# A change to a kernel

A Trainium2 kernel in Tile. Each change is traced through the code before it is run; then its result is given, and at the end why.

## The inputs

From the reference program:

~~~python
D_MODEL = 1024
BATCH = 1
SEQ = 2048
DEPTH = 1
CHUNK = 64
N_MIXERS = 2
CONV_WIDTH = 3
N_HEADS = 16
HEAD_DIM = D_MODEL // N_HEADS
LEFT_CHUNKS = 8
BAND = (LEFT_CHUNKS + 1) * CHUNK
MAX_REL_DIST = 256
N_REL = 2 * MAX_REL_DIST + 1
D_FF = (((8 * D_MODEL + 2) // 3 + 255) // 256) * 256
N_CONV_LAYERS = (DEPTH + N_MIXERS - 1) // N_MIXERS
N_ATTN_LAYERS = DEPTH // N_MIXERS
N_ADA = 6
RMS_EPS = 1e-6
NEG_INF = -1e30
kernel_name = "hybrid_conv_chunkattn_sandwich_adaln"
_drawn_inputs = setup_inputs
def setup_inputs(seed: int = 0) -> dict:
    key = jax.random.key(seed)
    ks = jax.random.split(key, 14)
    f32 = jnp.float32
    sd = D_MODEL ** -0.5
    x = jax.random.normal(ks[0], (BATCH, SEQ, D_MODEL), f32)
    c = jax.random.normal(ks[1], (BATCH, D_MODEL), f32)
    ada_w = jax.random.normal(ks[2], (DEPTH, D_MODEL, N_ADA * D_MODEL), f32) * (0.5 * sd)
    ada_b = jax.random.normal(ks[3], (DEPTH, N_ADA * D_MODEL), f32) * 0.02
    norm_gains = 1.0 + 0.02 * jax.random.normal(ks[4], (DEPTH, 4, D_MODEL), f32)
    conv_w_in = jax.random.normal(ks[5], (N_CONV_LAYERS, D_MODEL, 3 * D_MODEL), f32) * sd
    conv_w = jax.random.normal(ks[6], (N_CONV_LAYERS, CONV_WIDTH, D_MODEL), f32) * (CONV_WIDTH ** -0.5)
    conv_w_out = jax.random.normal(ks[7], (N_CONV_LAYERS, D_MODEL, D_MODEL), f32) * sd
    attn_w_qkv = jax.random.normal(ks[8], (N_ATTN_LAYERS, D_MODEL, 3 * D_MODEL), f32) * sd
    attn_rel_bias = jax.random.normal(ks[9], (N_ATTN_LAYERS, N_HEADS, N_REL), f32) * 0.1
    attn_w_out = jax.random.normal(ks[10], (N_ATTN_LAYERS, D_MODEL, D_MODEL), f32) * sd
    ffn_w_gate_up = jax.random.normal(ks[11], (DEPTH, D_MODEL, 2 * D_FF), f32) * sd
    ffn_w_down = jax.random.normal(ks[12], (DEPTH, D_FF, D_MODEL), f32) * (D_FF ** -0.5)
    return {"x": x, "c": c, "ada_w": ada_w, "ada_b": ada_b, "norm_gains": norm_gains,
            "conv_w_in": conv_w_in, "conv_w": conv_w, "conv_w_out": conv_w_out,
            "attn_w_qkv": attn_w_qkv, "attn_rel_bias": attn_rel_bias, "attn_w_out": attn_w_out,
            "ffn_w_gate_up": ffn_w_gate_up, "ffn_w_down": ffn_w_down}
def setup_inputs(seed=0):
    import zlib
    import numpy as np
    out = dict(_drawn_inputs(seed))
    spreads = {}
    factors = {'norm_gains': 3.769}
    for name, (base, spread) in spreads.items():
        noise = np.random.default_rng([zlib.crc32(name.encode()), seed]).standard_normal(out[name].shape)
        drawn = base * np.exp(spread * noise) if base else spread * noise
        out[name] = __import__('jax').numpy.asarray(drawn.astype(out[name].dtype))
    for name, factor in factors.items():
        out[name] = (out[name] * factor).astype(out[name].dtype)
    return out
~~~

## The kernel

This version passes the check below. Parts that the changes do not touch are left out, as marked.

~~~python
from contextlib import ExitStack
from functools import partial
import numpy as np
import concourse.bass as bass
import concourse.tile as tile
from concourse import mybir
from concourse._compat import with_exitstack
F32 = mybir.dt.float32
F32R = mybir.dt.float32r
AF = mybir.ActivationFunctionType
ALU = mybir.AluOpType
P = 128
D = 1024
T = 2048
FF = 2816
KD = D // P
NF = FF // P
FH = NF // 2
EPS = 1e-6
CH = 512
NU = 2
SUBS = ((0, 4), (4, 4), (8, 3))
LEAD = 3
WHOLE, BLOCKS, SUMS, HIGH, LOW = 5, 9, 7, 5, 4
NBIG, NWP, NRAW, NTMP, NRB = 16, 7, 13, 9, 2
VB, VG, VW, VC = 0, 48, 80, 104
FEATURES = {"P1": "A11", "P2": "A12", "P3": "S4", "P4": "A22", "P5": "S1", "P6": "S2", "P7": "S3"}
LEAD_TURN = ("P1", "P2", "P7", "P6", "P5", "P3", "P4")
STEP_TURN = ("P1", "P2", "P6", "P5", "P3", "P7", "P4")
# ... lines 30 to 44 left out
):
    nc = tc.nc
    class Engine:
        def __init__(self, engine):
            self.engine = engine
        def __getattr__(self, op):
            f = getattr(self.engine, op)
            def emit(*args, **kwargs):
                return tc.keep_in_program_order(f(*args, **kwargs))
            return emit
    V, A, PE, G, SP = map(Engine, (nc.vector, nc.scalar, nc.tensor, nc.gpsimd, nc.sync))
    const = ctx.enter_context(tc.tile_pool(name="const", bufs=1))
    sb = ctx.enter_context(tc.tile_pool(name="sb", bufs=1))
    dram = ctx.enter_context(tc.tile_pool(name="dram", bufs=1, space=bass.MemoryType.DRAM))
    ps = ctx.enter_context(tc.tile_pool(name="ps", bufs=1, space=bass.MemoryType.PSUM))
    def big(name, dt=F32):
        return sb.tile([P, 4, CH], dt, tag="big", bufs=NBIG, name=name)
    def raw(name):
        return sb.tile([P, CH], F32, tag="raw", bufs=NRAW, name=name)
    def pair(name):
        return sb.tile([P, 2, CH], F32, tag="wp", bufs=NWP, name=name)
    def tmp(name):
        return sb.tile([P, CH + 2], F32, tag="tmp", bufs=NTMP, name=name)
    def small(n, name):
        return sb.tile([P, n], F32, tag="small", bufs=16, name=name)
    def bank(name):
        return ps.tile([P, CH], F32, tag="mm", bufs=8, name=name)
    now = [0]
    waiting = []
    def later(slots, f):
        waiting.append((now[0] + slots, len(waiting), f))
    def run(gen):
        def step():
            n = next(gen, None)
            if n is not None:
                later(n, step)
        step()
    def due():
        while True:
            ready = [w for w in waiting if w[0] <= now[0]]
            if not ready:
                return
            for w in sorted(ready, key=lambda w: w[:2]):
                waiting.remove(w)
                w[2]()
    def spare_bank():
        s = slots[min(int(now[0]), len(slots) - 1)]
        return s.ph.kind in ("in", "gu") or s.op not in ("P1", "P2")
    vt = const.tile([P, 112], F32, name="vt")
    SP.dma_start(vt, vec)
    ident = const.tile([P, P], F32, name="ident")
    SP.dma_start(ident, eye)
    one = const.tile([P, P], F32, name="one")
    V.memset(one, 1.0)
    mean = const.tile([P, 1], F32, name="mean")
    V.memset(mean, 1.0 / D)
    mhalf = const.tile([P, 4], F32, name="mhalf")
    V.memset(mhalf, -0.5)
    carry = const.tile([P, KD, 2], F32, name="carry")
    V.memset(carry, 0.0)
    cact = const.tile([P, KD], F32, name="cact")
    A.activation(cact, vt[:, VC : VC + KD], AF.Silu)
    V.tensor_scalar(vt[:, VG : VG + 4 * KD], vt[:, VG : VG + 4 * KD], -0.5, None, ALU.mult)
    mA = [const.tile([P, KD], F32, name=f"mA{i}") for i in range(2)]
    mB = [const.tile([P, KD], F32, name=f"mB{i}") for i in range(2)]
    mG = [const.tile([P, KD], F32, name=f"mG{i}") for i in range(2)]
    def col(t, k):
        return t[:, k : k + 1]
    def mod_fold(m, k, s):
        i, which = m // 3, m % 3
        b = col(vt, VB + m * KD + k)
        if which == 0:
            V.tensor_tensor(col(mB[i], k), s, b, ALU.add)
            return
        t = small(1, f"mf{m}_{k}")
        V.tensor_tensor(t, s, b, ALU.add)
        if which == 1:
            V.scalar_tensor_tensor(col(mA[i], k), t, 1.0, col(vt, VG + 2 * i * KD + k), ALU.add, ALU.mult)
        else:
            V.tensor_tensor(col(mG[i], k), t, col(vt, VG + (2 * i + 1) * KD + k), ALU.mult)
    def columns(row, r, n=4):
        A.copy(r[0:1, : n * P], row[0:1, : n * P])
        for c in range(n):
            PE.transpose(row[:, c : c + 1], r[0:1, c * P : (c + 1) * P], ident[0:1, 0:1])
    def mods_later(ms):
        for m in ms:
            for q in range(4):
                acc = sb.tile([P, 2 * P], F32, tag="acc", bufs=1, name=f"acc{m}_{q}")
                t = None
                for h in range(5):
                    last, t = t, None
                    if h < 4:
                        t = raw(f"ada{m}_{q}_{h}")
                        SP.dma_start(t, ada[((m - 2) * 4 + q) * 4 + h])
                    if last is not None:
                        for i in range(2):
                            weigh(acc, last[:, i * 256 : i * 256 + 256], 2 * h - 2 + i)
                    yield 2
                yield 1
                while not spare_bank():
                    yield 1
                pt = bank(f"pm{m}_{q}")
                for c in range(2):
                    PE.matmul(pt[:, c : c + 1], acc[:, c * P : (c + 1) * P], one[:, 0:1], start=True, stop=True)
                yield 0.5
                for c in range(2):
                    mod_fold(m, 2 * q + c, pt[:, c : c + 1])
    def weigh(acc, w, k):
        if k == 0:
            V.tensor_scalar(acc, w, col(cact, k), None, ALU.mult)
        else:
            V.scalar_tensor_tensor(acc, w, col(cact, k), acc, ALU.mult, ALU.add)
    def root(v, name):
        p, t = small(4, name + "p"), small(4, name + "t")
        G.tensor_tensor(p, v, mhalf, ALU.pow)
        yield 1
        q = sb.tile([P, 4], F32, tag="q", bufs=8, name=name + "q")
        V.tensor_tensor(t, p, p, ALU.mult)
        V.tensor_tensor(t, t, v, ALU.mult)
        V.scalar_tensor_tensor(q, t, -3.0, p, ALU.add, ALU.mult)
        return q
    def at_once(gen):
        while True:
            try:
                next(gen)
            except StopIteration as e:
                return e.value
    def diagonal(q, name):
        dg = tmp(name + "d")
        for t in range(4):
            V.tensor_scalar(dg[:, t * P : (t + 1) * P], ident, q[:, t : t + 1], None, ALU.mult)
        return dg
    def spread(dg, name):
        ps_ = bank(name + "b")
        PE.matmul(ps_, one, dg[:, :CH], start=True, stop=True)
        rb = sb.tile([P, CH], F32, tag="rb", bufs=NRB, name=name + "r")
        A.copy(rb, ps_)
        return rb
    def spread_later(q, name, put):
        dg = diagonal(q, name)
        yield 2
        put(spread(dg, name))
    def norm_of_sums(acc, name):
        st = bank(name + "s")
        for t in range(4):
            PE.matmul(st[:, t : t + 1], acc[:, t * P : (t + 1) * P], mean, start=True, stop=True)
        v = small(4, name + "v")
        V.tensor_scalar(v, st[:, :4], EPS, None, ALU.add)
        yield 1
        return (yield from root(v, name))
    def norm_of_rows(g, name, put):
        s = [small(4, f"{name}a{i}") for i in range(2)]
        for t in range(4):
            for i in range(2):
                xr = raw(f"xr{g}{t}{i}")
                r0 = g * CH + t * P
                SP.dma_start(xr, x[r0 : r0 + P, i * CH : (i + 1) * CH])
                yield 2
                A.activation(xr, xr, AF.Square, scale=1.0 / 32.0, accum_out=s[i][:, t : t + 1])
        yield 1
        v = small(4, name + "v")
        V.tensor_tensor(v, s[0], s[1], ALU.add)
        V.tensor_scalar(v, v, EPS, None, ALU.add)
        yield 1
        q = yield from root(v, name)
        yield 1
        yield from spread_later(q, name, put)
    def scratch(shape, name):
        return dram.tile(shape, F32, name=name)
# ... lines 214 to 216 left out
    z_d = [[scratch([P, KD, CH], f"z{u}{c}") for c in range(2)] for u in range(NU)]
    x1_d = [[scratch([P, KD, CH], f"x1{u}{c}") for c in range(2)] for u in range(NU)]
    z2_d = [[scratch([P, KD, CH], f"z2{u}{c}") for c in range(2)] for u in range(NU)]
    weights = {"in": w_in, "out": w_out, "gu": w_gu, "down": w_down}
    kept = {}
    def width(kind, grp):
        return P * (SUBS[grp // 4][1] if kind == "down" else 4)
    def load_block(kind, grp, b):
        n = width(kind, grp)
        t = raw(f"{kind}{grp}b{b}")
        SP.dma_start(t[:, :n], weights[kind][grp, b][:, :n])
        return t[:, :n]
    class Blocks:
        NEEDS = {"P1": ("11",), "P2": ("21",), "P7": ("12", "22"), "P6": ("12", "22", "11+")}
        AFTER = {"P5": ("P2", "P6")}
        FROM = {"11": 0, "12": 1, "22": 2, "21": 3, "11+": 0}
        def __init__(self, kind, grp):
            self.kind, self.grp, self.b, self.split, self.summed = kind, grp, {}, {}, set()
        def load(self, op):
            for i in self.NEEDS.get(op, ()):
                if i not in self.b:
                    self.b[i] = load_block(self.kind, self.grp, self.FROM[i])
        def sum(self, op):
            b = self.b
            if op in ("P7", "P6") and "T3" not in self.summed:
                self.summed.add("T3")
                G.tensor_tensor(b["12"], b["22"], b["12"], ALU.subtract)
            if op == "P6":
                G.tensor_tensor(b["11+"], b["12"], b["11+"], ALU.add)
            if op == "P5":
                G.tensor_tensor(b["21"], b["21"], b["11+"], ALU.subtract)
                G.tensor_tensor(b["11+"], b["22"], b["11+"], ALU.subtract)
        def operand(self, op):
            return self.b[{"P1": "11", "P2": "21", "P3": "22", "P4": "21", "P5": "11+", "P6": "11+", "P7": "12"}[op]]
    class Between(Blocks):
        TURN = ("P1", "P3", "P5", "P2", "P7", "P6", "P4")
        NEEDS = {"P1": ("11",), "P3": ("22",), "P5": ("12",), "P2": ("21",)}
        AFTER = {"P5": ("P1",), "P6": ("P5",), "P4": ("P2",)}
        def sum(self, op):
            b = self.b
            if op == "P5":
                V.tensor_tensor(b["11"], b["12"], b["11"], ALU.subtract)
            elif op == "P7":
                V.tensor_tensor(b["12"], b["22"], b["12"], ALU.subtract)
            elif op == "P6":
                V.tensor_tensor(b["11"], b["22"], b["11"], ALU.subtract)
            elif op == "P4":
                V.tensor_tensor(b["21"], b["21"], b["11"], ALU.subtract)
        def operand(self, op):
            return self.b[{"P1": "11", "P3": "22", "P5": "11", "P2": "21", "P7": "12", "P6": "11", "P4": "21"}[op]]
    class Weight:
        def __init__(self, kind, grp, op, of, keep=False, ks=None):
            self.kind, self.grp, self.op, self.of, self.keep = kind, grp, op, of, keep
            self.key = (kind, grp, op)
            self.n = width(kind, grp)
            self.cols = slice(ks[0] * P, (ks[-1] + 1) * P) if ks else slice(0, self.n)
            if of:
                of.split[op] = self
        def whole(self):
            if self.of is None:
                self.w = pair(f"{self.kind}{self.grp}{self.op}k")
                n = self.cols.stop - self.cols.start
                SP.dma_start(self.w[:, :, :n], kept[self.key][:, :, self.cols])
        def blocks(self):
            if self.of:
                self.of.load(self.op)
        def sums(self):
            if self.of:
                for op in self.of.AFTER.get(self.op, ()):
                    advance("low", self.of.split[op].place)
                self.of.sum(self.op)
        def high(self):
            if self.of:
                self.t = self.of.operand(self.op)
                self.w = pair(f"{self.kind}{self.grp}{self.op}")
                A.copy(self.w[:, 0, : self.n].bitcast(F32R), self.t)
        def low(self):
            if self.of:
                w, n = self.w, self.n
                V.tensor_tensor(w[:, 1, :n].bitcast(F32R), self.t, w[:, 0, :n], ALU.subtract)
                if self.keep:
                    kept[self.key] = scratch([P, 2, CH], f"k{self.kind}{self.grp}{self.op}")
                    later(1, lambda: A.dma_start(kept[self.key][:, :, :n], w[:, :, :n]))
    class Phase:
        def __init__(self, kind, u):
            self.kind, self.u, self.name = kind, u, f"{kind}{u}"
            self.A = {}
            if kind == "in":
                self.groups = [(f, j) for j in ((0, 1, 2, 3), (1, 0, 2, 3))[u] for f in ("c", "C", "b")]
            elif kind == "gu":
                self.groups = [("g", f + FH * i) for f in range(FH) for i in range(2)]
            else:
                self.groups = [("z", i) for i in range(4)]
            self.state = [Group(self, n, *g) for n, g in enumerate(self.groups)]
    class Slot:
        def __init__(self, ph, n, op, sub=0):
            self.ph, self.n, self.op, self.sub = ph, n, op, sub
            self.g = ph.state[n]
            self.key, self.ks, subs = 0, range(4), 1
            if ph.kind == "down":
                self.key, self.ks, subs = sub, range(SUBS[sub][1]), len(SUBS)
            elif ph.kind == "out" and op in ("P1", "P2"):
                self.ks, subs = (range(3), range(3, 4))[sub], 2
            self.first, self.last = sub == 0, sub == subs - 1
            if ph.kind == "in":
                self.grp = 3 * self.g.i + n % 3
            else:
                self.grp = sub * 4 + n if ph.kind == "down" else n
    def resident(ph):
        s = [Slot(ph, n, op) for op in LEAD_TURN for n in range(LEAD)]
        for n in range(LEAD, len(ph.groups)):
            s += [Slot(ph, n, "P1"), Slot(ph, n, "P2")]
            if n > LEAD:
                s.append(Slot(ph, n - 1, "P3"))
            s += [Slot(ph, n, "P6"), Slot(ph, n, "P7")]
            if n > LEAD:
                s.append(Slot(ph, n - 1, "P4"))
            s.append(Slot(ph, n, "P5"))
        return s + [Slot(ph, n, "P3"), Slot(ph, n, "P4")]
    def lockstep(ph):
        if ph.kind == "down":
            turn = [("P1", 0), ("P1", 1), ("P2", 0), ("P2", 1), ("P1", 2), ("P2", 2)]
            turn += [(op, s) for op in STEP_TURN[2:] for s in range(len(SUBS))]
        else:
            turn = [("P1", 0), ("P2", 0), ("P1", 1), ("P2", 1)] + [(op, 0) for op in STEP_TURN[2:]]
        s = [Slot(ph, n, op, sub) for op, sub in turn for n in range(4)]
        if ph.last:
            s[-12:] = sorted(s[-12:], key=lambda x: (x.n, x.sub))
        return s
    class Group:
        def __init__(self, ph, n, what, i):
            self.ph, self.n, self.what, self.i = ph, n, what, i
            self.name = f"{ph.name}{what}{i}"
            self.done = set()
        def dst(self, c):
            if self.what == "z":
                tok, n = {"11": (0, self.i), "21": (1, self.i), "22": (1, self.i + 4)}[c]
                return self.ph.z(tok, n)
            if self.what == "g" and c != "22" and self.n != LEAD - 1:
                return self.act(c == "21")
            t = tmp(f"{self.name}_{c}")
            setattr(self, "t" + c, t)
            return t[:, 2:]
        def act(self, tok):
            k, pos = self.i % FH, 2 * (self.i // FH)
            if k not in self.ph.y:
                self.ph.y[k] = big(f"{self.ph.name}a{k}")
            return self.ph.y[k][:, pos + tok, :]
        def after(self, op):
# ... lines 366 to 382 left out
            self.done.add(op)
            if op in ("P5", "P7") and {"P5", "P7"} <= self.done:
                V.tensor_tensor(self.c22, self.pd, self.c22, ALU.add)
                self.ready("22")
        def ready(self, c):
            self.done.add(c)
            getattr(self, "ready_" + self.what)(c)
        def ready_c(self, c, lower=0):
            ph, j = self.ph, self.i + lower
            if c == "12":
# ... lines 393 to 395 left out
                self.taps(t, j, 2 * (lower // 4))
            if {"21", "22"} <= self.done and c in ("21", "22"):
                t = self.t21
                V.tensor_tensor(t[:, 2:], t[:, 2:], self.t22[:, 2:], ALU.mult)
                V.tensor_copy(t[:, 0:2], self.t11[:, CH : CH + 2])
                V.tensor_copy(carry[:, j, :], t[:, CH : CH + 2])
                self.taps(t, j, 2 * (lower // 4) + 1)
        def ready_C(self, c):
            self.ready_c(c, 4)
        def taps(self, u, j, pos):
            ph = self.ph
            if self.i not in ph.y:
                ph.y[self.i] = big(f"{ph.name}y{self.i}")
            t = ph.y[self.i][:, pos, :]
            w = lambda tap: col(vt, VW + tap * KD + j)
            def rest():
                V.scalar_tensor_tensor(t, u[:, 1 : CH + 1], w(1), t, ALU.mult, ALU.add)
                V.scalar_tensor_tensor(t, u[:, 0:CH], w(0), t, ALU.mult, ALU.add)
            later(0.5, lambda: A.activation(t, u[:, 2:], AF.Copy, scale=w(2)))
            later(1, rest)
        def ready_b(self, c):
            ph = self.ph
            if c == "12":
                both = (0, self.c11), (2, self.pa)
            elif c == "21":
                both = (1, self.c21), (3, self.c22)
            else:
                return
            t = ph.y[self.i]
            for pos, src in both:
                V.tensor_tensor(t[:, pos, :], src, t[:, pos, :], ALU.mult)
            if c == "12":
                later(1, partial(store_operands, y_d[ph.u], self.i, ("A11", t[:, 0, :]), ("A12", t[:, 2, :])))
            if {"12", "21"} <= self.done:
                run(sums(t, y_d[ph.u], self.i, f"{self.name}s"))
        def ready_g(self, c):
            if c in ("11", "21"):
                t = self.c11 if c == "11" else self.c21
                later(1, lambda: A.activation(t, t, AF.Silu))
            elif c == "12":
                V.tensor_tensor(self.act(0), self.pa, self.c11, ALU.mult)
            if c == "21":
                later(2, self.last_g)
        def last_g(self):
            ph, k = self.ph, self.i % FH
            V.tensor_tensor(self.act(1), self.c21, self.c22, ALU.mult)
            if self.i >= FH:
                later(1, partial(store_operands, act_d[ph.u], k, ("A11", ph.y[k][:, 0, :]), ("A12", ph.y[k][:, 2, :])))
                run(sums(ph.y[k], act_d[ph.u], k, f"{self.name}s"))
        def ready_z(self, c):
            ph = self.ph
            tok, n = {"11": (0, self.i), "12": (0, self.i + 4), "21": (1, self.i), "22": (1, self.i + 4)}[c]
            z = ph.z(tok, n)
            if c == "12":
                A.copy(z, self.pa)
            add_square(ph.acc, tok, z, f"{ph.name}q{tok}{n}", V if ph.last and c == "21" else G, 0.5 if ph.last else 1)
            ph.tiles_done[tok] += 1
            ph.tile_ready(tok, n, z)
            if ph.tiles_done[tok] == KD:
                ph.half_ready(tok)
    def add_square(acc, key, z, name, E=G, lag=1):
        if key not in acc:
            acc[key] = tmp(name)
            A.activation(acc[key][:, :CH], z, AF.Square)
        else:
            sq = tmp(name)
            A.activation(sq[:, :CH], z, AF.Square)
            later(lag, lambda: E.tensor_tensor(acc[key][:, :CH], acc[key][:, :CH], sq[:, :CH], ALU.add))
    def store_operands(d, k, *os):
        for o, src in os:
            SP.dma_start(d[o][:, k, :], src)
    def sums(t, d, k, name):
        s1, s2, s4 = (tmp(f"{name}{i}")[:, :CH] for i in (1, 2, 4))
        store = partial(store_operands, d, k)
        yield 1
        V.tensor_tensor(s1, t[:, 1, :], t[:, 3, :], ALU.add)
# ... lines 472 to 483 left out
    def high(t, kn, name):
        hi = big(name + "h", F32R)
        A.copy(hi[:, :kn, :], t[:, :kn, :])
        return hi
    def low(t, hi, kn, name=None):
        lo = big(name + "l", F32R) if name else t.bitcast(F32R)
        V.tensor_tensor(lo[:, :kn, :], t[:, :kn, :], hi[:, :kn, :].bitcast(F32), ALU.subtract)
        return hi, lo
    def scaled(t, i, kk, rb, k4):
        V.scalar_tensor_tensor(t[:, k4, :], t[:, k4, :], col(mA[i], kk * 4 + k4), rb, ALU.mult, ALU.mult)
    def shifted(t, i, kk, k4):
        A.activation(t[:, k4, :], t[:, k4, :], AF.Identity, bias=col(mB[i], kk * 4 + k4))
    class Features:
        def __init__(self, ph, src, rb, i):
            self.ph, self.src, self.rb, self.i, self.t, self.hi = ph, src, rb, i, {}, {}
            self.place = {"a": (0, 0), "b": (0, 1), "c": (1, 0), "d": (1, 1)}
        def load(self, *keys):
            for key in keys:
                self.t[key] = big(f"{self.ph.name}{key}")
                self.src(self.t[key], *self.place[key])
        def scale(self, key, k4s=range(4)):
            tok, kk = self.place[key]
            for k4 in k4s:
                scaled(self.t[key], self.i, kk, self.rb[tok], k4)
        def shift(self, key, k4s=range(4)):
            for k4 in k4s:
                shifted(self.t[key], self.i, self.place[key][1], k4)
        def s3(self):
            t = self.t
            t["e"] = big(f"{self.ph.name}e")
            V.tensor_tensor(t["e"], t["a"], t["c"], ALU.subtract)
        def s1(self):
            V.tensor_tensor(self.t["c"], self.t["c"], self.t["d"], ALU.add)
        def s2(self):
            V.tensor_tensor(self.t["a"], self.t["c"], self.t["a"], ALU.subtract)
        def s4(self):
            V.tensor_tensor(self.t["b"], self.t["b"], self.t["a"], ALU.subtract)
        SOURCE = {"A11": "a", "A12": "b", "S3": "e", "S2": "a", "S1": "c", "S4": "b", "A22": "d"}
        def high(self, op):
            self.hi[op] = high(self.t[self.SOURCE[op]], 4, self.ph.name + op)
        def low(self, op):
            self.ph.A[op, 0] = low(self.t[self.SOURCE[op]], self.hi[op], 4, self.ph.name + op)
    def normalized(f, at, early):
        for op, off, step in (
            ("P1", -12, partial(f.load, "a")), ("P1", -8, partial(f.scale, "a")), ("P1", -7, partial(f.shift, "a")),
            ("P1", -6, partial(f.high, "A11")), ("P1", -5, partial(f.low, "A11")),
            ("P2", -9, partial(f.load, "b")), ("P2", -6, partial(f.scale, "b")), ("P2", -5, partial(f.shift, "b")),
            ("P2", -4, partial(f.high, "A12")), ("P2", -3, partial(f.low, "A12")),
            ("P7", -11, partial(f.load, "c")), ("P7", -8, partial(f.scale, "c")), ("P7", -7, partial(f.shift, "c")),
            ("P7", -6, f.s3), ("P7", -5, partial(f.high, "S3")), ("P7", -4, partial(f.low, "S3")),
            ("P6", -12, partial(f.load, "d")), ("P6", -9, partial(f.scale, "d")), ("P6", -8, partial(f.shift, "d")),
            ("P6", -7, f.s1), ("P6", -6, f.s2), ("P6", -5, partial(f.high, "S2")), ("P6", -4, partial(f.low, "S2")),
            ("P5", -6, partial(f.high, "S1")), ("P5", -5, partial(f.low, "S1")),
            ("P3", -8, f.s4), ("P3", -6, partial(f.high, "S4")), ("P3", -5, partial(f.low, "S4")),
            ("P4", -7, partial(f.high, "A22")), ("P4", -6, partial(f.low, "A22")),
        ):
            at(op, off - early, step)
    def loaded(ph, slots, first):
        d = (y_d if ph.kind == "out" else act_d)[ph.u]
        tiles = {}
        for n, s in enumerate(slots):
            if s.n == 0:
                op = FEATURES[s.op]
                k0 = SUBS[s.key][0] if ph.kind == "down" else 0
                k = slice(s.ks[0], s.ks[-1] + 1)
                name = f"{ph.name}{op}{s.key}"
                if (op, s.key) not in tiles:
                    tiles[op, s.key] = {}
                def load(op=op, k0=k0, k=k, t=tiles[op, s.key], name=name):
                    if not t:
                        t[0] = big(name)
                    SP.dma_start(t[0][:, k, :], d[op][:, k0 + k.start : k0 + k.stop, :])
                def upper(k=k, t=tiles[op, s.key], name=name):
                    if len(t) < 2:
                        t[1] = big(name + "h", F32R)
                    A.copy(t[1][:, k, :], t[0][:, k, :])
                def lower(op=op, key=s.key, k=k, t=tiles[op, s.key]):
                    lo = t[0].bitcast(F32R)
                    V.tensor_tensor(lo[:, k, :], t[0][:, k, :], t[1][:, k, :].bitcast(F32), ALU.subtract)
                    ph.A[op, key] = t[1], lo
                late = ph.kind == "down" and s.op == "P1" and s.sub == 2 or ph.kind == "out" and s.op in ("P1", "P2") and s.sub
                schedule(first + n - (4 if late else 6), load)
                schedule(first + n - (2 if late else 4), upper)
                schedule(first + n - (1 if late else 3), lower)
    phases = [Phase(k, u) for k, u in (("in", 0), ("out", 0), ("in", 1), ("out", 1),
                                       ("gu", 0), ("down", 0), ("gu", 1), ("down", 1))]
    slots, first, own = [], {}, {}
    for ph in phases:
        ph.last = ph is phases[-1]
        own[ph.name] = s = resident(ph) if ph.kind in ("in", "gu") else lockstep(ph)
        ph.y, ph.parts, ph.acc, ph.tiles_done = {}, {}, {}, [0, 0]
        if slots and slots[-1].ph.kind in ("in", "gu"):
            first[ph.name] = len(slots) - 2
            slots[-2:] = s[:2] + slots[-2:] + s[2:]
        else:
            first[ph.name] = len(slots)
            slots += s
    events = {}
    def schedule(slot, f):
        events.setdefault(max(slot, 0), []).append(f)
    order, of = [], {}
    in_between = {"in0": [("out", g) for g in range(4)], "in1": [("gu", g) for g in range(LEAD)],
                  "gu0": [("down", g) for g in range(12)]}
    extra = {}
    for name, groups in in_between.items():
        extra[name] = [Weight(k, g, op, b, True) for k, g in groups for b in [Between(k, g)]
                       for op in Between.TURN]
    count = {}
    position = []
    for s in slots:
        ph = s.ph
        whole = ph.kind in ("out", "down") or s.n < LEAD and ph.name != "in0"
        if whole:
            w = Weight(ph.kind, s.grp, s.op, None, ks=s.ks if ph.kind == "out" else None)
        else:
            b = of.setdefault((ph.name, s.n), Blocks(ph.kind, s.grp))
            w = Weight(ph.kind, s.grp, s.op, b, ph.name == "in0" and LEAD <= s.n < 2 * LEAD)
        s.w = w
        position.append(len(order))
        order.append(w)
        if s.n >= LEAD and extra.get(ph.name):
            n = count[ph.name] = count.get(ph.name, 0) + 1
            total = 7 * (len(ph.groups) - LEAD)
            every = 7 * len(in_between[ph.name])
            while extra[ph.name] and every - len(extra[ph.name]) < n * every / (total - 6):
                order.append(extra[ph.name].pop(0))
    position += [len(order) - 1] * 16
    for i, w in enumerate(order):
        w.place = i
    steps = {"whole": [0, WHOLE], "blocks": [0, BLOCKS], "low": [0, LOW], "high": [0, HIGH], "sums": [0, SUMS]}
    BEFORE = {"low": "high", "high": "sums", "sums": "blocks"}
    def advance(step, to):
        st = steps[step]
        while st[0] <= to:
            if step in BEFORE:
                advance(BEFORE[step], st[0])
            getattr(order[st[0]], step)()
            st[0] += 1
    def supply(i):
        for step, (_, ahead) in steps.items():
            advance(step, position[i + ahead])
    rb1 = {}
    def put(d, key, rb):
        d[key] = rb
    def after_out(ph, tok):
        u = ph.u
        rb = {}
        yield 5
        q = yield from norm_of_sums(ph.acc[tok], f"n{u}{tok}")
        yield 22 + 10 * tok
        yield from spread_later(q, f"n{u}{tok}", partial(put, rb, 0))
        acc = {}
        tiles = {}
        def load(k):
            z, xt = raw(f"zz{u}{tok}{k}"), raw(f"xx{u}{tok}{k}")
            SP.dma_start(z, z_d[u][tok][:, k, :])
            SP.dma_start(xt, xt_d[u * 2 + tok, k // 4][:, (k % 4) * CH : (k % 4 + 1) * CH])
            tiles[k] = z, xt
        load(0)
        yield 2
        for k in range(KD):
            if k + 1 < KD:
                load(k + 1)
            z, xt = tiles.pop(k)
            V.scalar_tensor_tensor(z, z, col(mG[0], k), rb[0], ALU.mult, ALU.mult)
            V.tensor_tensor(xt, xt, z, ALU.add)
            later(1, partial(add_square, acc, 0, xt, f"nq{u}{tok}{k}"))
            later(2, partial(A.dma_start, x1_d[u][tok][:, k, :], xt))
            yield 2
        yield 5
        rb1[u, tok] = yield from norm_of_sums(acc[0], f"m{u}{tok}")
    def after_down(ph, tok):
        u = ph.u
        rb = {}
        if ph.last and tok:
            yield 1
            yield from last_half(ph)
            return
        yield 4
        q = yield from norm_of_sums(ph.acc[tok], f"o{u}{tok}")
        if not ph.last:
            yield 22 + 10 * tok
        yield from spread_later(q, f"o{u}{tok}", partial(put, rb, 0))
        tiles = {}
        def load(k):
            xt = raw(f"xo{u}{tok}{k}")
            SP.dma_start(xt, x1_d[u][tok][:, k, :])
            if ph.last:
                z = ph.z(tok, k)
            else:
                z = raw(f"zo{u}{tok}{k}")
                SP.dma_start(z, z2_d[u][tok][:, k, :])
            tiles[k] = z, xt
        load(0)
        yield 2
        for k in range(KD):
            if k + 1 < KD:
                load(k + 1)
            z, xt = tiles.pop(k)
            V.scalar_tensor_tensor(z, z, col(mG[1], k), rb[0], ALU.mult, ALU.mult)
            V.tensor_tensor(xt, xt, z, ALU.add)
            later(1, partial(A.dma_start, out_tile(u, tok, k), xt))
            yield 2
    def out_tile(u, tok, k):
        return out[u * 2 + tok, k // 4][:, (k % 4) * CH : (k % 4 + 1) * CH]
    POOLS = (5, 6, 7)
    def last_half(ph):
        u, tok = ph.u, 1
        st = bank("lasts")
        for t in range(4):
            PE.matmul(st[:, t : t + 1], ph.acc[tok][:, t * P : (t + 1) * P], mean, start=True, stop=True)
        v = small(4, "lastv")
        V.tensor_scalar(v, st[:, :4], EPS, None, ALU.add)
        dg = diagonal(at_once(root(v, "last")), "last")
        b = bank("lastb")
        PE.matmul(b, one, dg[:, :CH], start=True, stop=True)
        rb = sb.tile([P, CH], F32, tag="rb", bufs=NRB, name="lastr")
        A.copy(rb, b)
        mine = [k for k in range(KD) if k not in POOLS]
        for n in range(len(mine)):
            if n < len(POOLS):
                k = POOLS[n]
                z, xt = ph.z(tok, k), ph.xt[k]
                G.tensor_tensor(z, z, rb, ALU.mult)
                G.tensor_tensor(xt, xt, z, ALU.add)
            k = mine[n]
            z, xt = ph.z(tok, k), ph.xt[k]
            V.scalar_tensor_tensor(z, z, col(mG[1], k), b, ALU.mult, ALU.mult)
            V.tensor_tensor(xt, xt, z, ALU.add)
            SP.dma_start(out_tile(u, tok, k), xt)
        for k in POOLS:
            SP.dma_start(out_tile(u, tok, k), ph.xt[k])
        yield
    def before_last(ph):
        ph.xt = {}
        for k in range(KD):
            ph.xt[k] = raw(f"xl{k}")
            SP.dma_start(ph.xt[k], x1_d[ph.u][1][:, k, :])
        yield 1
        for k in POOLS:
            z = ph.z(1, k)
            A.activation(z, z, AF.Copy, scale=col(mG[1], k))
    for ph in phases:
        if ph.kind not in ("out", "down"):
            continue
        ph.zt = {}
        def z(tok, n, ph=ph):
            if (tok, n // 4) not in ph.zt:
                ph.zt[tok, n // 4] = big(f"{ph.name}z{tok}{n // 4}")
            return ph.zt[tok, n // 4][:, n % 4, :]
        def tile_ready(tok, n, zt, ph=ph):
            if not ph.last:
                d = (z_d if ph.kind == "out" else z2_d)[ph.u][tok]
                later(1, partial(SP.dma_start, d[:, n, :], zt))
        def half_ready(tok, ph=ph):
            run((after_out if ph.kind == "out" else after_down)(ph, tok))
        ph.z, ph.tile_ready, ph.half_ready = z, tile_ready, half_ready
    def from_xt(u):
        return lambda t, tok, kk: SP.dma_start(t, xt_d[u * 2 + tok, kk].rearrange("p (a b) -> p a b", a=4))
    def start():
        ph = phases[0]
        rb, mods, rows, accs = {}, {}, {}, {}
        f = Features(ph, from_xt(0), rb, 0)
        def fetch_mod(q):
            mods[q] = []
            for i in range(2):
                t = big(f"ada{q}_{i}")
                SP.dma_start(t, ada1[q * 2 + i].rearrange("p (a b) -> p a b", a=4))
                mods[q].append(t)
        def shifts(q):
            rows[q] = bank(f"pms{q}")
            for k in range(KD):
                w = mods[q][k // 4][:, k % 4, :256]
                PE.matmul(rows[q][0:1, :256], col(cact, k), w, start=k == 0, stop=k == KD - 1)
        def scales(q, ks=range(KD)):
            if ks[0] == 0:
                accs[q] = tmp(f"am{q}")[:, :256]
            for k in ks:
                weigh(accs[q], mods[q][k // 4][:, k % 4, 256:], k)
        def factors(q):
            row = rows[q]
            columns(row, mods[q][0][:, 0, :], 2)
            for c in range(2):
                PE.matmul(row[:, 2 + c : 3 + c], accs[q][:, c * P : (c + 1) * P], one[:, 0:1], start=True, stop=True)
            for c in range(2):
                mod_fold(1, 2 * q + c, row[:, 2 + c : 3 + c])
                mod_fold(0, 2 * q + c, row[:, c : c + 1])
        def squares(key, eng):
            sq = big(f"sq{key}")
            for k4 in range(4):
                t = f.t[key][:, k4, :]
                if eng is A:
                    A.activation(sq[:, k4, :], t, AF.Square)
                else:
                    V.tensor_tensor(sq[:, k4, :], t, t, ALU.mult)
            return sq
        def means(tok, sqs):
            st = bank(f"st{tok}")
            for c in range(4):
                for i, sq in enumerate(sqs):
                    for k4 in range(4):
                        PE.matmul(st[:, c : c + 1], sq[:, k4, c * P : (c + 1) * P], mean,
                                  start=i + k4 == 0, stop=i == 1 and k4 == 3)
            v = small(4, f"v{tok}")
            V.tensor_scalar(v, st[:, :4], EPS, None, ALU.add)
            return diagonal(at_once(root(v, f"r{tok}")), f"r{tok}")
        parts = {}
        def upper(op, key, k4s):
            f.scale(key, k4s)
            f.shift(key, k4s)
            if op not in parts:
                parts[op] = ph.A[op, 0] = big(f"{ph.name}{op}h", F32R), big(f"{ph.name}{op}l", F32R)
            for k4 in k4s:
                A.copy(parts[op][0][:, k4, :], f.t[key][:, k4, :])
        def lower(op, key, k4s):
            hi, lo = parts[op]
            for k4 in k4s:
                V.tensor_tensor(lo[:, k4, :], f.t[key][:, k4, :], hi[:, k4, :].bitcast(F32), ALU.subtract)
        def split(to):
            advance("high", to)
            advance("low", to)
        def part(first, ks):
            for n in range(3):
                multiply(slots[first + n], ks)
        f.load("a", "b")
        fetch_mod(0)
# ... lines 810 to 842 left out
        scales(3)
        f.scale("c")
        f.shift("c")
        factors(3)
# ... lines 847 to 850 left out
        f.low("S3")
        f.scale("d")
        f.shift("d")
        part(3, (2, 3))
# ... lines 855 to 858 left out
        f.low("S2")
        for i, step in ((7, partial(f.high, "S1")), (8, partial(f.low, "S1")), (9, f.s4), (10, partial(f.high, "S4")),
                        (11, partial(f.low, "S4")), (12, partial(f.high, "A22")), (13, partial(f.low, "A22"))):
            schedule(i, step)
    for ph in phases[1:]:
        f = first[ph.name]
        if ph.kind in ("out", "down"):
            loaded(ph, own[ph.name], f)
            continue
        turn = {}
        for i, s in enumerate(slots):
            if s.ph is ph and s.n == 0 and s.op not in turn:
                turn[s.op] = i
        def at(op, off, fn, turn=turn):
            schedule(turn[op] + off, fn)
        if ph.kind == "in":
            rb_in = {}
            for tok in range(2):
                g = ph.u * 2 + tok
                schedule(f - 64 + 26 * tok, lambda g=g, tok=tok: run(norm_of_rows(g, f"r{g}", partial(put, rb_in, tok))))
            normalized(Features(ph, from_xt(ph.u), rb_in, 0), at, 0)
        else:
            rb = {}
            src = lambda t, tok, kk, u=ph.u: SP.dma_start(t, x1_d[u][tok][:, kk * 4 : kk * 4 + 4, :])
            for tok, op in ((0, "P1"), (1, "P7")):
                go = lambda u=ph.u, tok=tok, rb=rb: run(spread_later(rb1[u, tok], f"h{u}{tok}", partial(put, rb, tok)))
                at(op, -12 - 2 * ph.u, go)
            normalized(Features(ph, src, rb, 1), at, 2 * ph.u)
    schedule(22, lambda: run(mods_later((2, 3, 4))))
    schedule(first["down0"] + 22, lambda: run(mods_later((5,))))
    schedule(first["down1"] + 73, lambda: run(before_last(phases[-1])))
    def multiply(s, ks=None):
        g, op = s.g, s.op
        ks = ks or s.ks
        if s.first and op in ("P1", "P2", "P7") and ks[0] == 0:
            t = bank(f"{s.ph.name}{op}_{s.n}")
            setattr(g, {"P1": "pa", "P2": "pb", "P7": "pd"}[op], t)
        acc = {"P2": "pb", "P7": "pd", "P4": "pd"}.get(op, "pa")
        acc = getattr(g, acc)
        hi, lo = s.ph.A[FEATURES[op], s.key]
        begin = s.first and op in ("P1", "P2", "P7")
        last = s.last and ks[-1] == s.ks[-1]
        for k in ks:
            c = slice((k - s.ks[0]) * P, (k - s.ks[0] + 1) * P)
            wh, wl = s.w.w[:, 0, c].bitcast(F32R), s.w.w[:, 1, c].bitcast(F32R)
            PE.matmul(acc, wh, hi[:, k, :], start=begin and k == 0, stop=False, skip_group_check=True)
            PE.matmul(acc, wl, hi[:, k, :], start=False, stop=False, skip_group_check=True)
            PE.matmul(acc, wh, lo[:, k, :], start=False, stop=last and k == ks[-1], skip_group_check=True)
        if last:
            g.after(op)
    start()
    for i, s in enumerate(slots):
        if i < 2 * LEAD:
            continue
        now[0] = i
# ... lines 914 to 923 left out
def kernel(x, c, ada_w, ada_b, norm_gains, conv_w_in, conv_w, conv_w_out,
# ... lines 925 to 929 left out
    def blocks(w, pairs, subs):
        w = asn(w)
        half = w.shape[0] // 2
        r = np.zeros((len(subs) * len(pairs), 4, P, CH), np.float32)
        for s, (k0, kn) in enumerate(subs):
            for n, (c1, c2) in enumerate(pairs):
                for b, (h, c) in enumerate(((0, c1), (0, c2), (1, c2), (1, c1))):
                    t = w[h * half + k0 * P : h * half + (k0 + kn) * P, c * P : (c + 1) * P]
                    r[s * len(pairs) + n, b, :, : kn * P] = t.reshape(kn, P, P).transpose(1, 0, 2).reshape(P, kn * P)
        return r
    aw = asn(ada_w)[0]
# ... lines 941 to 957 left out
    args = [nc.dram_tensor(n, a.shape, F32, kind="ExternalInput").ap() for n, a in arrays.items()]
    args.append(nc.dram_tensor("out_d", (T // CH, 2, P, 4 * CH), F32, kind="ExternalOutput").ap())
# ... lines 960 to 965 left out
~~~

## The check

Each version is built for the chip and then run in the instruction-level simulator with its race detector on. The run must end, and the outputs must be finite and agree with the reference within bounds. A version can fail by a data race, a semaphore race, a deadlock, NaN or inf, wrong values, a read of memory that it has not written, or a refusal by the build. The simulator fills memory that was never written with NaN and refuses most reads of bytes that still belong to an earlier tile. Tile gives a tile its slot at its first write; tiles of one tag take their slots in the order in which the code first writes them, while other ready work may be reordered; a deadlock over slots is found when the kernel is built. The race detector takes semaphore waits and drains, with what follows from them, as order. Queue order serves between TensorE's matmuls and transposes, except in the row-tile case below; on another engine it does not order a compute instruction's write after an earlier compute instruction's read, whatever the distance. It also counts as data races, when nothing orders them, two engines on one PSUM bank and 32-partition quadrant, reads included; two matmuls from different row tiles of one tiling mode into one bank and quadrant; and two Pool instructions in which different Q7 cores both read or both write the same 16 partitions, the cores being counted from each operand's start partition. A wait on an engine's compute instruction covers its earlier compute instructions. Most reads of SBUF or PSUM bytes last written under another tensor's name are refused, padding included.

## Change 1, to the kernel above

~~~diff
--- before.py
+++ after.py
@@ -126,7 +126,7 @@
         A.copy(r[0:1, : n * P], row[0:1, : n * P])
         for c in range(n):
             PE.transpose(row[:, c : c + 1], r[0:1, c * P : (c + 1) * P], ident[0:1, 0:1])
-    def mods_later(ms):
+    def mods_later(ms, pace):
         for m in ms:
             for q in range(4):
                 acc = sb.tile([P, 2 * P], F32, tag="acc", bufs=1, name=f"acc{m}_{q}")
@@ -139,8 +139,8 @@
                     if last is not None:
                         for i in range(2):
                             weigh(acc, last[:, i * 256 : i * 256 + 256], 2 * h - 2 + i)
-                    yield 2
-                yield 1
+                    yield pace
+                yield 2
                 while not spare_bank():
                     yield 1
                 pt = bank(f"pm{m}_{q}")
@@ -182,7 +182,7 @@
         return rb
     def spread_later(q, name, put):
         dg = diagonal(q, name)
-        yield 2
+        yield 4
         put(spread(dg, name))
     def norm_of_sums(acc, name):
         st = bank(name + "s")
@@ -296,7 +296,7 @@
                 V.tensor_tensor(w[:, 1, :n].bitcast(F32R), self.t, w[:, 0, :n], ALU.subtract)
                 if self.keep:
                     kept[self.key] = scratch([P, 2, CH], f"k{self.kind}{self.grp}{self.op}")
-                    later(1, lambda: A.dma_start(kept[self.key][:, :, :n], w[:, :, :n]))
+                    later(2, lambda: A.dma_start(kept[self.key][:, :, :n], w[:, :, :n]))
     class Phase:
         def __init__(self, kind, u):
             self.kind, self.u, self.name = kind, u, f"{kind}{u}"
@@ -411,8 +411,8 @@
             def rest():
                 V.scalar_tensor_tensor(t, u[:, 1 : CH + 1], w(1), t, ALU.mult, ALU.add)
                 V.scalar_tensor_tensor(t, u[:, 0:CH], w(0), t, ALU.mult, ALU.add)
-            later(0.5, lambda: A.activation(t, u[:, 2:], AF.Copy, scale=w(2)))
-            later(1, rest)
+            later(1.5, lambda: A.activation(t, u[:, 2:], AF.Copy, scale=w(2)))
+            later(2.5, rest)
         def ready_b(self, c):
             ph = self.ph
             if c == "12":
@@ -431,11 +431,11 @@
         def ready_g(self, c):
             if c in ("11", "21"):
                 t = self.c11 if c == "11" else self.c21
-                later(1, lambda: A.activation(t, t, AF.Silu))
+                later(2 if c == "11" else 1.5, lambda: A.activation(t, t, AF.Silu))
             elif c == "12":
                 V.tensor_tensor(self.act(0), self.pa, self.c11, ALU.mult)
             if c == "21":
-                later(2, self.last_g)
+                later(2.5, self.last_g)
         def last_g(self):
             ph, k = self.ph, self.i % FH
             V.tensor_tensor(self.act(1), self.c21, self.c22, ALU.mult)
@@ -582,8 +582,9 @@
     def schedule(slot, f):
         events.setdefault(max(slot, 0), []).append(f)
     order, of = [], {}
-    in_between = {"in0": [("out", g) for g in range(4)], "in1": [("gu", g) for g in range(LEAD)],
-                  "gu0": [("down", g) for g in range(12)]}
+    in_between = {"in0": [("out", g) for g in range(4)], "out0": [("down", g) for g in range(2)],
+                  "in1": [("gu", g) for g in range(LEAD)] + [("down", 2)],
+                  "out1": [("down", g) for g in range(3, 5)], "gu0": [("down", g) for g in range(5, 12)]}
     extra = {}
     for name, groups in in_between.items():
         extra[name] = [Weight(k, g, op, b, True) for k, g in groups for b in [Between(k, g)]
@@ -592,18 +593,18 @@
     position = []
     for s in slots:
         ph = s.ph
-        whole = ph.kind in ("out", "down") or s.n < LEAD and ph.name != "in0"
+        whole = ph.kind in ("out", "down") or s.n < LEAD and ph.name != "in0" or ph.name == "in1" and s.grp >= 3
         if whole:
             w = Weight(ph.kind, s.grp, s.op, None, ks=s.ks if ph.kind == "out" else None)
         else:
             b = of.setdefault((ph.name, s.n), Blocks(ph.kind, s.grp))
-            w = Weight(ph.kind, s.grp, s.op, b, ph.name == "in0" and LEAD <= s.n < 2 * LEAD)
+            w = Weight(ph.kind, s.grp, s.op, b, ph.name == "in0" and s.n >= LEAD)
         s.w = w
         position.append(len(order))
         order.append(w)
-        if s.n >= LEAD and extra.get(ph.name):
+        if (s.n >= LEAD or ph.kind == "out") and extra.get(ph.name):
             n = count[ph.name] = count.get(ph.name, 0) + 1
-            total = 7 * (len(ph.groups) - LEAD)
+            total = len(own[ph.name]) if ph.kind == "out" else 7 * (len(ph.groups) - LEAD)
             every = 7 * len(in_between[ph.name])
             while extra[ph.name] and every - len(extra[ph.name]) < n * every / (total - 6):
                 order.append(extra[ph.name].pop(0))
@@ -628,7 +629,7 @@
     def after_out(ph, tok):
         u = ph.u
         rb = {}
-        yield 5
+        yield 7
         q = yield from norm_of_sums(ph.acc[tok], f"n{u}{tok}")
         yield 22 + 10 * tok
         yield from spread_later(q, f"n{u}{tok}", partial(put, rb, 0))
@@ -647,10 +648,10 @@
             z, xt = tiles.pop(k)
             V.scalar_tensor_tensor(z, z, col(mG[0], k), rb[0], ALU.mult, ALU.mult)
             V.tensor_tensor(xt, xt, z, ALU.add)
-            later(1, partial(add_square, acc, 0, xt, f"nq{u}{tok}{k}"))
-            later(2, partial(A.dma_start, x1_d[u][tok][:, k, :], xt))
+            later(2, partial(add_square, acc, 0, xt, f"nq{u}{tok}{k}"))
+            later(3, partial(A.dma_start, x1_d[u][tok][:, k, :], xt))
             yield 2
-        yield 5
+        yield 7
         rb1[u, tok] = yield from norm_of_sums(acc[0], f"m{u}{tok}")
     def after_down(ph, tok):
         u = ph.u
@@ -659,7 +660,7 @@
             yield 1
             yield from last_half(ph)
             return
-        yield 4
+        yield 4 if ph.last else 7
         q = yield from norm_of_sums(ph.acc[tok], f"o{u}{tok}")
         if not ph.last:
             yield 22 + 10 * tok
@@ -875,17 +876,18 @@
             rb_in = {}
             for tok in range(2):
                 g = ph.u * 2 + tok
-                schedule(f - 64 + 26 * tok, lambda g=g, tok=tok: run(norm_of_rows(g, f"r{g}", partial(put, rb_in, tok))))
+                schedule(f - 66 + 26 * tok, lambda g=g, tok=tok: run(norm_of_rows(g, f"r{g}", partial(put, rb_in, tok))))
             normalized(Features(ph, from_xt(ph.u), rb_in, 0), at, 0)
         else:
             rb = {}
             src = lambda t, tok, kk, u=ph.u: SP.dma_start(t, x1_d[u][tok][:, kk * 4 : kk * 4 + 4, :])
             for tok, op in ((0, "P1"), (1, "P7")):
                 go = lambda u=ph.u, tok=tok, rb=rb: run(spread_later(rb1[u, tok], f"h{u}{tok}", partial(put, rb, tok)))
-                at(op, -12 - 2 * ph.u, go)
+                at(op, -14 - 2 * ph.u, go)
             normalized(Features(ph, src, rb, 1), at, 2 * ph.u)
-    schedule(22, lambda: run(mods_later((2, 3, 4))))
-    schedule(first["down0"] + 22, lambda: run(mods_later((5,))))
+    schedule(first["out0"] + 14, lambda: run(mods_later((2,), 1)))
+    schedule(first["in1"] + 30, lambda: run(mods_later((3, 4), 1.5)))
+    schedule(first["down0"] + 22, lambda: run(mods_later((5,), 2)))
     schedule(first["down1"] + 73, lambda: run(before_last(phases[-1])))
     def multiply(s, ks=None):
         g, op = s.g, s.op
~~~

### Trace

1. The hunks, in order.
   - `mods_later` takes `pace`, and its tail yield goes from 1 to 2. It touches tags `raw`, `acc` and `mm`.
   - `spread_later` waits 4 slots, so a `tmp` diagonal lives longer.
   - The kept store goes from `later(1` to `later(2`, so `wp` tiles live longer.
   - `taps`: the activation moves from 0.5 to 1.5 and `rest` from 1 to 2.5. It touches the `big` tile `ph.y[self.i]`.
   - `ready_g` and `last_g` lags become 2 or 1.5, and 2.5.
   - `in_between` spreads the down groups over out0, in1, out1 and gu0.
   - `whole` covers in1 groups with `s.grp >= 3`, and in0 keeps all `s.n >= LEAD`.
   - Extras run in out phases with `total = len(own[ph.name])`.
   - `after_out` and `after_down` lags grow, and the `f - 66` and `-14` starts move.
   - Modulation runs are split in three.

2. Does every in1 whole read have a kept tile? `grp = 3 * g.i + n % 3`. In1 orders j as 1, 0, 2, 3, so n = 0..2 gives 3..5, n = 3..5 gives 0..2, and n = 6..11 gives 6..11. In0 keeps n = 3..11, which is 3..11. Only 0..2 are rebuilt from blocks. The keys `(kind, grp, op)` match.

3. Are all down groups kept before down0? The lists are 0–1, 2, 3–4 and 5–11: twelve groups, none twice. For out0, `len(own)` is 9 turns × 4 = 36, and `every` is 14, so the loop empties by n = 30. For in1, `every` is 28 against 63 − 6 = 57. For gu0 it is 49 against 133 − 6 = 127. All are emptied before their phase ends. Every list empties early enough for its first reader.

4. Can the later kept store deadlock `wp`, with 7 slots? The store sits on ACT two slots after `low`, and a later `A.copy` into a reused slot also sits on ACT. For a weight at index p first reached by `position[i+4]`, p is above `position[i+3]`. At slot i+2, `high` reaches `position[i+7]`. With about 0.49 extras per slot, `position[i+7] - position[i+3]` is about 4 + 2 = 6, so the copy reaches at most about p+5. Tile p's slot is wanted by p+7. Mixing whole and split weights shifts this by about one place. The store precedes the copy that needs its slot.

5. Raw pressure: in1 now holds blocks, extras, `after_out` loads and ada tiles together. From about in1 + 30, at pace 1.5, two ada tiles join roughly four to six `zz`/`xx` tiles and the block tiles, against `NRAW` 13. Each ada tile is released by `weigh` one pace later, and V is not fed by a load behind it at that distance. The exact total needs left-out loop lines. This remains a possible stall, not a shown cycle.

6. Modulation values: m = 2 starts at out0 + 14. Four q at about 5 + 2 + 0.5 slots take some 30 slots plus bank waits. `after_out` first multiplies by `mG[0]` after 7 + 2 + 22 + 4 + 2 slots from the tok 0 half, about in1 + 28, while m = 2 ends near out0 + 44, about in1 + 8 (out0 holds 36 slots). m = 3 and 4 start at in1 + 30 and take about 10 slots per q, roughly 80 slots in all. They end around in1 + 110, before gu0's scale, which follows in1's 84 slots and out1's 36. These writes precede their reads in the code.

7. Now `taps`. Does `ready_b` always come after the taps of its tile? In steady order the C group's P4 is at t0 and its `rest` falls at t0 + 2.5. The b group's P5 is at t0 + 1, then the next P1 and P2, then b's P3 at t0 + 4, and b's P4 at t0 + 7. `rest` comes first there. At the phase end the interleaving `slots[-2:] = s[:2] + slots[-2:] + s[2:]` again puts b's P3 at t0 + 4 and its P4 at t0 + 5. Those places hold.

8. The lead trips are different. `[Slot(ph, n, op) for op in LEAD_TURN for n in range(LEAD)]` runs one op over n = 0, 1, 2, which are c, C and b of one j. P3 is the sixth op, so in0's slots 15, 16 and 17 are P3 of c, C and b. `pa` accumulates P1, P6, P5 and P3, so "12" is complete after P3.

9. Run it. For c at 15, the activation is at 16.5 and `rest` at 17.5. For C at 16, the activation is at 17.5 and `rest` at 18.5. For b at 17, `ready_b("12")` takes `both = (0, self.c11), (2, self.pa)` and emits `V.tensor_tensor(t[:, pos, :], src, t[:, pos, :], ALU.mult)`. Under the old lags C's activation fell at 16.5 and `rest` at 17, just in front of slot 17. Under the new ones pos 0 lacks two taps, and pos 2 of `ph.y[0]`, the C position `2 * (lower // 4)`, has had no write at all.

10. Can a line close that? The body of `after` is partly left out, so a delay special to b cannot be excluded. A delay equal for all three groups keeps the one-slot distance, and 1.5 exceeds it. The printed P5/P7 branch calls `self.ready("22")` at once. The same order recurs in the leads of in1, and at P4 (slots 19 and 20) for pos 3.

11. Does Tile repair this? It orders accesses as the code emits them, so the later activation becomes a write after the V read. The read of pos 2 stands first. The bytes come from a rotating `big` slot, either never written or last written under a name such as a squares or feature tile.

12. Remaining lags: Silu for g "11" at 2 slots follows P2 (slots 3..5 of a lead), and P3 comes twelve slots later. "21" has Silu at 1.5 and `last_g` at 2.5, in order. `add_square` at +2 and the store at +3 precede the norm after a `yield 7`. None of these lags changes an operand's engine or memory.

13. Weighing: raw and `tmp` pressure is possible but unshown. The lead inversion follows from printed numbers on every schedule, unless a hidden delay in `after` sets b apart. The forecast is a refused read of unwritten or stale bytes in `ph.y[0]` pos 2, with some room left for those hidden lines.

Verdict before the run: it reads memory that it has not written, or goes out of bounds (chance of passing: 34 in 100).

### Result

The version read memory that it had not written, or went out of bounds.

~~~text
RuntimeError: Attempt to read data for sbuf tensor in0y0_819 (id: 126) accessed memory that's potentially conflicting with
  - in0b_129 (line 61, id: 20)
~~~

## Trying a fix

Steps 9 to 11: `in0y0_819` is `ph.y[0]`, read at pos 2 by b's `ready_b` before C's delayed taps; its bytes still belong to `in0b_129`, a `big` tile. Lead groups need the 0.5 and 1 lags. The same slip leaves `mA[1]` columns 6 and 7 behind gu0's scaling.

~~~diff
--- before.py
+++ after.py
@@ -412,6 +412,7 @@
                 V.scalar_tensor_tensor(t, u[:, 1 : CH + 1], w(1), t, ALU.mult, ALU.add)
                 V.scalar_tensor_tensor(t, u[:, 0:CH], w(0), t, ALU.mult, ALU.add)
-            later(1.5, lambda: A.activation(t, u[:, 2:], AF.Copy, scale=w(2)))
-            later(2.5, rest)
+            lags = (1.5, 2.5) if self.n >= LEAD else (0.5, 1)
+            later(lags[0], lambda: A.activation(t, u[:, 2:], AF.Copy, scale=w(2)))
+            later(lags[1], rest)
         def ready_b(self, c):
             ph = self.ph
@@ -887,5 +888,5 @@
             normalized(Features(ph, src, rb, 1), at, 2 * ph.u)
     schedule(first["out0"] + 14, lambda: run(mods_later((2,), 1)))
-    schedule(first["in1"] + 30, lambda: run(mods_later((3, 4), 1.5)))
+    schedule(first["in1"] + 30, lambda: run(mods_later((3, 4), 1)))
     schedule(first["down0"] + 22, lambda: run(mods_later((5,), 2)))
     schedule(first["down1"] + 73, lambda: run(before_last(phases[-1])))
~~~

Lead taps again precede b; later groups keep the new lags and four slots of room. At pace 1.5, `spare_bank` holds a column pair through out1's P1 and P2, so the last fold comes near in1 + 121, after `scale` of b at in1 + 117; pace 1 brings it to about 101. Raw, `tmp` and `wp` slots during in1 and the out phases remain uncounted, and could hide a deadlock. Chance of passing: 57 in 100.

The patched version passed the check.

The run confirms that the patched version passes; it was not run on a chip. The lead lags cure the refused read. The pace hunk, not run alone, is unproven. Given up are the longer lead lags and pace 1.5. "four slots of room" does not hold at a phase's end. If "12" is complete after P3 and "21" after P4, which rests on the left-out lines of `after`, b reads C's taps at its own P3 and P4. In the steady order each comes seven slots after C's, so `rest` at 2.5 leaves 4.5; at the end b's P4 comes five slots after C's P4, which leaves 2.5. The feared slot deadlock did not appear.

## Why change 1 failed

The deciding rule is the check's: most reads of SBUF or PSUM bytes last written under another tensor's name are refused, and this one was. Before the change, C's lags of 0.5 and 1 put its activation and `rest` no later than b's slot.

A second rule would decide the pace: a read emitted before its only write has nothing to wait for and meets memory never written, filled with NaN, or an earlier tile's bytes.

A chip would be harmed: by the code, the product takes stale features, and pos 0 lacks two taps.

The trace in hindsight. The trace's forecast was right. Steps 8 to 10 decided it; the result settles step 10's doubt about `after`.

Step 6 is false. "about in1 + 8": two in0 slots sit inside out0, so it is about in1 + 6. "They end around in1 + 110, before gu0's scale": `spare_bank` refuses out1's P1/P2 slots, in1 + 82, 83 and 86 to 99. The sixth q then folds at about 101, the seventh at 111, the last at 121, after b's scaling at 117. No run tested this second fault alone. By the same count, the patched version at pace 1 folds the last q at about in1 + 101.

Step 5's raw pressure rested on left-out lines; the patched version starts the same loads at in1 + 30 and passes without a deadlock.

To carry over. When a change lengthens emission lags in a slot schedule, recompute each delayed first write against its reader in the lead order as well as the steady one. Include every wait condition, such as `spare_bank`, before calling a delayed producer early enough.
